# A change to a kernel

A Trainium2 kernel in raw Bass. Each change is traced through the code before it is run; then its result is given, and at the end why.

## The inputs

From the reference program:

~~~python
D_MODEL = 4096
BATCH = 1
SEQ = 256
DEPTH = 1
HEAD_DIM = 128
N_SB_HEADS = 16
N_DIL_HEADS = 16
SB_WIDTH = N_SB_HEADS * HEAD_DIM
DIL_WIDTH = N_DIL_HEADS * HEAD_DIM
MIX_WIDTH = SB_WIDTH + DIL_WIDTH
SPLIT_SIZES = (SB_WIDTH, SB_WIDTH, SB_WIDTH, SB_WIDTH, DIL_WIDTH, DIL_WIDTH, DIL_WIDTH, DIL_WIDTH)
IN_COLS = sum(SPLIT_SIZES)
SPLIT_POINTS = tuple(sum(SPLIT_SIZES[:i + 1]) for i in range(len(SPLIT_SIZES) - 1))
Q_BLOCK = 128
DIL_PAIRS = ((128, 1), (512, 4), (2048, 16))
ALIBI_MAX_BIAS = 8.0
EPS = 1e-6
kernel_name = 'hybrid_stickbreak_dilated_block'
_drawn_inputs = setup_inputs
def setup_inputs(seed: int = 0) -> dict:
    key = jax.random.key(seed)
    ks = jax.random.split(key, 10)
    x = jax.random.normal(ks[0], (BATCH, SEQ, D_MODEL), jnp.float32)
    c = jax.random.normal(ks[1], (BATCH, D_MODEL), jnp.float32)
    w_ada = jax.random.normal(ks[2], (DEPTH, D_MODEL, 3 * D_MODEL), jnp.float32) * D_MODEL ** -0.5
    b_ada = 0.01 * jax.random.normal(ks[3], (DEPTH, 3 * D_MODEL), jnp.float32)
    g_norm = 1.0 + 0.1 * jax.random.normal(ks[4], (DEPTH, D_MODEL), jnp.float32)
    w_in = jax.random.normal(ks[5], (DEPTH, D_MODEL, IN_COLS), jnp.float32) * D_MODEL ** -0.5
    g_sb = 1.0 + 0.1 * jax.random.normal(ks[6], (DEPTH, SB_WIDTH), jnp.float32)
    g_dil = 1.0 + 0.1 * jax.random.normal(ks[7], (DEPTH, DIL_WIDTH), jnp.float32)
    w_out = jax.random.normal(ks[8], (DEPTH, MIX_WIDTH, D_MODEL), jnp.float32) * MIX_WIDTH ** -0.5
    g_final = 1.0 + 0.1 * jax.random.normal(ks[9], (D_MODEL,), jnp.float32)
    return {'x': x, 'c': c, 'w_ada': w_ada, 'b_ada': b_ada, 'g_norm': g_norm,
            'w_in': w_in, 'g_sb': g_sb, 'g_dil': g_dil, 'w_out': w_out, 'g_final': g_final}
def setup_inputs(seed=0):
    import zlib
    import numpy as np
    out = dict(_drawn_inputs(seed))
    spreads = {}
    factors = {'b_ada': 4.867}
    for name, (base, spread) in spreads.items():
        noise = np.random.default_rng([zlib.crc32(name.encode()), seed]).standard_normal(out[name].shape)
        drawn = base * np.exp(spread * noise) if base else spread * noise
        out[name] = jnp.asarray(drawn.astype(out[name].dtype))
    for name, factor in factors.items():
        out[name] = (out[name] * factor).astype(out[name].dtype)
    return out
~~~

## The kernel

This version passes the check below. Parts that the changes do not touch are left out, as marked.

~~~python
from contextlib import ExitStack
import numpy as np
import concourse.bass as bass
from concourse import mybir
F32 = mybir.dt.float32
F32R = mybir.dt.float32r
BF16 = mybir.dt.bfloat16
I32 = mybir.dt.int32
ALU = mybir.AluOpType
ACT = mybir.ActivationFunctionType
AX = mybir.AxisListType
P = 128
S = 256
SB = S // P
D = 4096
KC = D // P
HEADS = 32
SB_HEADS = 16
HG = 4
# ... lines 20 to 49 stand in the diff
VW = P + 1
EPS = 1e-6
INV_SQRT_D = float(P) ** -0.5
# ... lines 53 to 63 stand in the diff
    x_rows = x.rearrange("o (s p) d -> p (o s) d", p=P)
    out_rows = out.rearrange("o (s p) d -> p (o s) d", p=P)
    ada_rows = w_ada.rearrange("l (k p) e -> (l k) p e", p=P)
    ada_tiles = w_ada.rearrange("l (t k p) e -> (l t) p k e", p=P, k=TK)
    in_tiles = w_in.rearrange("l (t k p) e -> (l t) p k e", p=P, k=TK)
    out_tiles = w_out.rearrange("l (t k p) e -> (l t) p k e", p=P, k=TK)
    with ExitStack() as ctx:
        def sb(name, shape, dt=F32):
            return ctx.enter_context(nc.sbuf_tensor(name, shape, dt))
        def sem(name):
            return ctx.enter_context(nc.semaphore(name))
        act_split = sb("act_split", [P, KC, 2 * S], F32R)
        act_t = sb("act_t", [P, KC, S])
        xnew = act_t[:, :, :].rearrange("p k s -> p (k s)").rearrange("p (s d) -> p s d", s=SB)
        ring = sb("ring", [P, RING, TILE])
        w_hi = sb("w_hi", [P, 2, TK, GW], F32R)
        w_lo = sb("w_lo", [P, 2, TK, GW], F32R)
        ada_acc = sb("ada_acc", [P, D])
        mod_acc = ada_acc[:, :].rearrange("p (j kk a e) -> p j kk a e", j=2, kk=2, a=2)
# ... lines 83 to 90 stand in the diff
        v_ones = sb("v_ones", [P, SB, HG, VW])
        attn = sb("attn", [P, 2 * HG * KEYS + 2 * KEYS + 2 * (KEYS + 2)])
        probs = attn[:, 0:HG * KEYS].rearrange("p (j c) -> p j c", j=HG)
        probs_t = attn[:, HG * KEYS:2 * HG * KEYS].rearrange("p (j c) -> p j c", j=HG)
        at = 2 * HG * KEYS
# ... lines 96 to 101 stand in the diff
        pos_n = scratch[:, KEYS:2 * KEYS].bitcast(I32)
        tmp = [scratch[:, (2 + i) * KEYS:(3 + i) * KEYS] for i in range(4)]
# ... lines 104 to 129 left out
        acc = ctx.enter_context(nc.psum_tensor("acc", [P, 4, 512], F32))
        att = ctx.enter_context(nc.psum_tensor("att", [P, 4, 512], F32))
        raw_ready = [sem(f"raw_ready{i}") for i in range(RING)]
        ring_used = sem("ring_used")
        hi_ready = sem("hi_ready")
# ... lines 135 to 143 stand in the diff
        x_ready = sem("x_ready")
        ident_ready = sem("ident_ready")
        zeroed = sem("zeroed")
# ... lines 147 to 157 left out
        mod_summed = sem("mod_summed")
# ... lines 159 to 162 left out
        ones_set = sem("ones_set")
# ... lines 164 to 188 left out
        scaled_v = sem("scaled_v")
        scaled_s = sem("scaled_s")
# ... lines 191 to 211 stand in the diff
            def tile(slot, src):
                sp.dma_start(ring[:, slot, :].rearrange("p (k e) -> p k e", k=TK), src).then_inc(raw_ready[slot], 16)
            def gate(slot, k, half):
# ... lines 215 to 253 stand in the diff
                            ng += 1
                        else:
# ... lines 256 to 262 left out
            def out_piece(v):
                sp.dma_start(g_final_row[:, :], g_final[bass.ds(v * GW, GW)].rearrange("(o e) -> o e", o=1)
                             .to_broadcast([P, GW])).then_inc(xg_ready, 16)
                sp.wait_ge(split_lo, 2 * TPU)
# ... lines 267 to 273 stand in the diff
                        if not isinstance(v, int) or v > 1:
                            sp.wait_ge(gained, v * SB - SB)
# ... lines 276 to 290 left out
        def _(pool):
            pool.memset(ident[:, :], 0.0).then_inc(ident_ready, 1)
            pool.wait_ge(ident_ready, 1)
            pool.affine_select(out=ident[:, :], in_=ident[:, :], compare_op=ALU.not_equal, fill=1.0, base=0,
                               pattern=[[-1, P]], channel_multiplier=1).then_inc(ident_ready, 1)
# ... lines 296 to 302 stand in the diff
            pool.memset(minus_half[:, :, :], -0.5).then_inc(ident_ready, 1)
            pool.wait_ge(ident_ready, 3)
            for s in range(SB):
# ... lines 306 to 312 left out
                pool.tensor_scalar(diag[:, :], ident[:, :], x_sum[:, s:s + 1], None, ALU.mult).then_inc(x_stat, 1)
            def act_lo(i, n):
                pool.wait_ge(split_hi, n + 1)
                pool.tensor_tensor(act_split[:, bass.ds(i * TK, TK), S:2 * S], act_t[:, bass.ds(i * TK, TK), :],
# ... lines 317 to 328 stand in the diff
            with pool.Fori(0, GROUPS - 1) as g:
# ... lines 330 to 337 left out
        def _(act):
# ... lines 339 to 359 left out
            def hi(slot, m, m1):
                act.activation(w_hi[:, m1, :, :].rearrange("p k e -> p (k e)"), ring[:, slot, :], ACT.Copy).then_inc(hi_ready, 1)
# ... lines 362 to 381 left out
            def take(g, t):
                if t < 2:
                    dst = (q_t, k_t)[t]
                    for j in range(HG):
# ... lines 386 to 395 stand in the diff
            def y_hi(i):
                if i == 0:
                    act.wait_ge(acc_done, OUT_ACC)
# ... lines 399 to 417 left out
            def y_job(G, j):
                act.wait_ge(y_turned, G * HG + j // 2 * 2 + 2)
                act.activation(act_t[:, bass.ds(G * HG + j, 1), :].rearrange("p o s -> p (o s)"),
                               att[:, j // 2, (j % 2) * S:(j % 2 + 1) * S], ACT.Copy,
                               scale=vec_t[:, bass.ds(G * HG + j + 2 * KC, 1)]).then_inc(y_taken, 1)
            def job(G, stick, t, n):
                if t == 0 and n < HG:
                    probs_job(G, stick, n)
# ... lines 426 to 472 stand in the diff
                    for i in range(TPU):
                        if t or i:
                            split(g, wide, t, i)
                        if t and i == 0:
                            take(g, t - 1)
# ... lines 478 to 484 stand in the diff
                group(g, False, False)
            G = GROUPS - 1
# ... lines 487 to 500 left out
            def gate_copy(v, par):
                act.wait_ge(gate_ready, v + 1)
                act.wait_ge(acc_taken, v * SB + OUT_ACC - SB)
                act.activation(gate_row[:, par, :], att[:, 2 + par, :], ACT.Copy).then_inc(gate_copied, 1)
# ... lines 505 to 511 stand in the diff
                    out_split(v, i)
# ... lines 513 to 527 left out
        def _(dve):
# ... lines 529 to 573 left out
            def lo(slot, par):
                dve.tensor_tensor(w_lo[:, par, :, :].rearrange("p k e -> p (k e)"), ring[:, slot, :],
                                  w_hi[:, par, :, :].rearrange("p k e -> p (k e)").bitcast(F32), ALU.subtract).then_inc(ring_used, 1)
            def modulate(j):
                dve.wait_ge(mod_summed, j + 1)
                dve.tensor_tensor(mod_t[:, :, :], att[:, 3, 0:2 * TK].rearrange("p (a k) -> p a k", a=2),
                                  bias_t[:, bass.ds(j, 1), :, :].rearrange("p o a k -> p (o a) k"), ALU.add).then_inc(mod_ready, 1)
                dve.wait_ge(mod_ready, j * 2 + 1)
                dve.scalar_tensor_tensor(mul_t[:, :], mod_t[:, 1, :], 1.0, vec_t[:, bass.ds(j * TK + KC, TK)],
                                         ALU.add, ALU.mult).then_inc(mod_ready, 1)
                dve.wait_ge(mod_ready, j * 2 + 2)
                for k in range(TK):
                    chunk = act_t[:, bass.ds(j * TK + k, 1), :].rearrange("p o s -> p (o s)")
                    ins = dve.tensor_scalar(chunk, chunk, mul_t[:, k:k + 1], mod_t[:, 0, k:k + 1], ALU.mult, ALU.add)
# ... lines 588 to 623 stand in the diff
            phase(PHASES - 1, 1)
            modulate(PHASES - 1)
            def gate_tile(slot, k, half):
                cols = ada_acc[:, half * (D // 2):(half + 1) * (D // 2)]
                dve.scalar_tensor_tensor(cols, ring[:, slot, :], c_t[:, bass.ds(k, 1)], cols, ALU.mult, ALU.add).then_inc(ring_used, 1)
# ... lines 629 to 647 stand in the diff
                                  ALU.mult).then_inc(acc_taken, 1)
# ... lines 649 to 670 stand in the diff
                gate_tile(n % RING, g * first[0] + first[1] + i // 2, i % 2)
            def take(g, t):
                if t < 2:
                    dst = (q_t, k_t)[t]
                    for j in range(HG):
                        dve.wait_ge(cross_ready, g * (2 * HG) + t * HG + j + 1 - 2 * HG)
                        if t == 0:
                            dve.scalar_tensor_tensor(dst[:, j, :], acc[:, j, 0:S], INV_SQRT_D, dst[:, j, :],
# ... lines 679 to 692 stand in the diff
                    dve.tensor_tensor_scan(left[:, j % 2, 0:P][:, ::-1], keep[:, j % 2, 0:P][:, ::-1],
                                           stop_mask[:, 0:P][:, ::-1], 1.0, ALU.mult, ALU.max)
                    dve.tensor_tensor_scan(left[:, j % 2, P + 1:KEYS + 1][:, ::-1], keep[:, j % 2, P:KEYS][:, ::-1],
                                           stop_mask[:, P:KEYS][:, ::-1], 1.0, ALU.mult, ALU.max).then_inc(left_ready, 1)
# ... lines 697 to 712 left out
            def variance_job(G, stick):
# ... lines 714 to 722 left out
                dve.scalar_tensor_tensor(den_sq[:, :, :], dens[:, :, :], EPS, dens[:, :, :], ALU.mult, ALU.mult).then_inc(den_step, 1)
                dve.wait_ge(den_step, n + 2)
                dve.scalar_tensor_tensor(sums[:, :, :], sums[:, :, :], 1.0 / P, den_sq[:, :, :], ALU.mult, ALU.add).then_inc(var_ready, 1)
            def norm_job(G, j):
# ... lines 727 to 734 stand in the diff
                    probs_job(G, stick, n)
# ... lines 736 to 742 left out
            def group(g, wide, stick):
                G = g - 1
                for t in range(UNITS):
                    m = 0
                    for i in range(TPU):
                        if t or i:
                            split(g, wide, t, i)
                        if t and i == 0:
# ... lines 751 to 761 stand in the diff
                group(g, False, False)
            G = GROUPS - 1
# ... lines 764 to 818 left out
        def _(pe):
# ... lines 820 to 846 left out
            def rows_tile(i, w, last, bank):
                for kk in range(TK):
                    k = i * TK + kk
                    for s in range(SB):
                        a_hi = act_split[:, k, s * P:(s + 1) * P]
                        a_lo = act_split[:, k, S + s * P:S + (s + 1) * P]
                        pe.matmul(acc[:, bank + s, :], a_hi, w_hi[:, w, kk, :], start=(k == 0), stop=False)
                        pe.matmul(acc[:, bank + s, :], a_hi, w_lo[:, w, kk, :], start=False, stop=False)
                        mm = pe.matmul(acc[:, bank + s, :], a_lo, w_hi[:, w, kk, :], start=False, stop=(k == KC - 1))
                        if last and kk == TK - 1:
                            mm.then_inc(acc_done, 1)
                if not last:
                    mm.then_inc(tile_done, 1)
            def packed_tile(i, w, first_bank, last):
                for kk in range(TK):
                    k = i * TK + kk
                    for e in range(HG):
                        dst = acc[:, first_bank + e // 2, (e % 2) * S:(e % 2 + 1) * S]
                        w_h, w_l = (a[:, w, kk, e * P:(e + 1) * P] for a in (w_hi, w_lo))
                        pe.matmul(dst, w_h, act_split[:, k, 0:S], start=(k == 0 and e % 2 == 0), stop=False, skip_group_check=True)
                        pe.matmul(dst, w_h, act_split[:, k, S:2 * S], start=False, stop=False, skip_group_check=True)
                        mm = pe.matmul(dst, w_l, act_split[:, k, 0:S], start=False, stop=(k == KC - 1), skip_group_check=True)
                        if last and kk == TK - 1 and e % 2 == 1:
                            mm.then_inc(acc_done, 1)
# ... lines 871 to 908 stand in the diff
                            mm = pe.matmul(att[:, 3, a * TK + k:a * TK + k + 1], mod_acc[:, j % 2, kk, a, k * P:(k + 1) * P],
                                           ones[:, 0:1], start=(kk == 0), stop=(kk == 1))
# ... lines 911 to 941 stand in the diff
                for j in range(HG):
                    pe.matmul(att[:, j, 0:P], q_t[:, j, 0:P], k_t[:, j, 0:P], start=True, stop=True)
                    pe.matmul(att[:, j, P:KEYS], q_t[:, j, P:S], k_t[:, j, :], start=True, stop=True).then_inc(scores_ready, 1)
# ... lines 945 to 959 left out
            def turn_y(G):
                pe.wait_ge(y_normed, G * HG + HG)
                for j in range(HG):
                    for s in range(SB):
                        mm = pe.transpose(att[:, j // 2, (j % 2) * S + s * P:(j % 2) * S + (s + 1) * P], y_nat[:, j, s, :], ident[:, :])
                    mm.then_inc(y_turned, 1)
            def group(g, wide, stick):
                unit(g, wide, 0)
                turn_probs(g - 1, stick)
# ... lines 969 to 976 stand in the diff
            with pe.Fori(1, WIDE_GROUPS) as g:
                group(g, True, True)
            with pe.Fori(WIDE_GROUPS, GROUPS) as g:
# ... lines 980 to 986 stand in the diff
                    if first and i == 5:
                        values(G)
                    if i == TPU - 1:
                        if first:
                            turn_y(G)
# ... lines 992 to 998 stand in the diff
            out_unit(0, 0, first=True)
# ... lines 1000 to 1018 left out
~~~

## The check

Each version is built for the chip and then run in the instruction-level simulator with its race detector on. The run must end, and the outputs must be finite and agree with the reference within bounds. A version can fail by a data race, a semaphore race, a deadlock, NaN or inf, wrong values, a read of memory that it has not written, or a refusal by the build. The simulator fills memory that was never written with NaN and refuses most reads of bytes that still belong to an earlier tile.

## Change 1, to the kernel above

~~~diff
--- before.py
+++ after.py
@@ -20,30 +20,40 @@
 GW = HG * P
 GROUPS = HEADS // HG
 SB_GROUPS = SB_HEADS // HG
-UNITS = 4
+PARTS = 4
+UNITS = 3
 TK = 4
 TPU = KC // TK
 TILE = TK * GW
 RING = 4
 PHASES = D // GW
 ADA_TILES = 2 * TPU
+ORDER = [("q", 0)] + [("z", G) for G in range(GROUPS)] + [("k", 0), ("v", 0)]
+Z0, NZ = 1, GROUPS
+PHASE = "a" * (ADA_TILES - len(ORDER) + 1) + "w" + "aw" * (len(ORDER) - 1)
+LAST = "wwwwgwwgwwgwwgw"
+assert PHASE.count("a") == ADA_TILES and PHASE.count("w") == LAST.count("w") == len(ORDER)
+assert len(PHASE) % RING == len(LAST) % RING == RING - 1
 FIRST_ENTRIES = ADA_TILES
-PHASE_ENTRIES = ADA_TILES + UNITS
-LAST_BASE = FIRST_ENTRIES + (PHASES - 1) * PHASE_ENTRIES
-ORDER = [0, 3, 1, 2]
-LAST = ["w", "w", "g", "w", "g", "w", "g", "g"]
-WIDE, NARROW = [3, 7, 10], [4]
+PHASE_USES = len(PHASE)
+LAST_BASE = FIRST_ENTRIES + (PHASES - 1) * (PHASE_USES + 1)
+LAST_USES = FIRST_ENTRIES + (PHASES - 1) * PHASE_USES
+SKIPPED = PHASES
+WIDE = [[2, 5, 8, 11], [2, 5, 8, 11], [2, 5, 8, 11]]
+NARROW = [[3, 8], [4], [4]]
 WIDE_GROUPS = SB_GROUPS + 1
 OUT_UNITS = D // GW
-WIDE_ENTRIES = UNITS * (TPU + len(WIDE))
-NARROW_ENTRIES = UNITS * (TPU + len(NARROW))
-PROJ_BASE = LAST_BASE + len(LAST)
+WIDE_GATES = sum(len(u) for u in WIDE)
+NARROW_GATES = sum(len(u) for u in NARROW)
+WIDE_ENTRIES = UNITS * TPU + WIDE_GATES
+NARROW_ENTRIES = UNITS * TPU + NARROW_GATES
+PROJ_BASE = LAST_BASE + len(LAST) + 1
 NARROW_BASE = PROJ_BASE + (WIDE_GROUPS - 1) * WIDE_ENTRIES
 OUT_BASE = NARROW_BASE + (GROUPS - WIDE_GROUPS) * NARROW_ENTRIES
-assert all(n % RING == 0 for n in (FIRST_ENTRIES, PHASE_ENTRIES, WIDE_ENTRIES, NARROW_ENTRIES, PROJ_BASE))
+assert all(n % RING == 0 for n in (FIRST_ENTRIES, LAST_BASE, WIDE_ENTRIES, NARROW_ENTRIES, PROJ_BASE))
 GATE_LAST = LAST.count("g") // 2
-GATE_WIDE = UNITS * len(WIDE) // 2
-GATE_NARROW = UNITS * len(NARROW) // 2
+GATE_WIDE = WIDE_GATES // 2
+GATE_NARROW = NARROW_GATES // 2
 GATE_BASE_NARROW = GATE_LAST + (WIDE_GROUPS - 1) * GATE_WIDE
 assert GATE_BASE_NARROW + (GROUPS - WIDE_GROUPS) * GATE_NARROW == KC
 KEYS = 3 * P
@@ -53,11 +63,12 @@
 SLOPES = [2.0 ** (-8.0 * (h + 1) / (HEADS - SB_HEADS)) for h in range(HEADS - SB_HEADS)]
 MASKED = -1.0e30
 WINDOW = 128
-ACC_PER_GROUP = 2 * HG + 2 * SB
-ACC_AT = [0, HG, 2 * HG, 2 * HG + SB]
+ACC_PER_GROUP = 2 * HG + SB
+ACC_AT = [0, HG, 2 * HG]
 ACC_FIRST = 2 * 3
 OUT_ACC = ACC_FIRST + (GROUPS - 1) * ACC_PER_GROUP
 TILES_FIRST = 3 * (TPU - 1)
+W_FIRST = TPU * len(ORDER)
 OUT_TILES = TILES_FIRST + (GROUPS - 1) * UNITS * (TPU - 1)
 MASK_STEPS = 14
 def build(nc, x, c, w_ada, b_ada, g_norm, w_in, g_sb, g_dil, w_out, g_final, out):
@@ -83,8 +94,7 @@
         heads_in = sb("heads_in", [P, 4, HG * S])
         q_t = heads_in[:, 0, :].rearrange("p (j s) -> p j s", j=HG)
         k_t = heads_in[:, 1, :].rearrange("p (j s) -> p j s", j=HG)
-        z_gate = heads_in[:, 2, :].rearrange("p (s e) -> p s e", s=SB)
-        z_sigma = heads_in[:, 3, :].rearrange("p (s e) -> p s e", s=SB)
+        squares = heads_in[:, 2, :].rearrange("p (s e) -> p s e", s=SB)
         y_nat = heads_in[:, 3, :].rearrange("p (j s d) -> p j s d", j=HG, s=SB)
         gate_row = heads_in[:, 0, :].rearrange("p (a e) -> p a e", a=2)
         res = heads_in[:, 1, :].rearrange("p (s e) -> p s e", s=SB)
@@ -96,6 +106,9 @@
         keep = attn[:, at:at + 2 * KEYS].rearrange("p (a c) -> p a c", a=2)
         at += 2 * KEYS
         left = attn[:, at:at + 2 * (KEYS + 2)].rearrange("p (a c) -> p a c", a=2)
+        z_sums = [heads_in[:, n, :] for n in (0, 1, 3)] + [
+            attn[:, n * HG * S:(n + 1) * HG * S] for n in range(4)] + [heads_in[:, 2, :]]
+        z_part = v_ones
         x_half = attn[:, 0:D]
         scratch = act_t[:, :, :].rearrange("p k s -> p (k s)")
         pos_t = scratch[:, 0:KEYS].bitcast(I32)
@@ -135,9 +148,11 @@
         tile_done = sem("tile_done")
         z_part_done = sem("z_part_done")
         z_part_taken = sem("z_part_taken")
+        z_summed = sem("z_summed")
+        sigma_ready = sem("sigma_ready")
+        z_ready = sem("z_ready")
         acc_done = sem("acc_done")
         cross_ready = sem("cross_ready")
-        sigma_ready = sem("sigma_ready")
         acc_taken = sem("acc_taken")
         vec_ready = sem("vec_ready")
         gate_seeded = sem("gate_seeded")
@@ -191,21 +206,35 @@
         out_done = sem("out_done")
         def acc_before(g, t):
             return g * ACC_PER_GROUP + ACC_AT[t] + ACC_FIRST - ACC_PER_GROUP
-        def gates_at(wide):
-            return WIDE if wide else NARROW
+        def gates_at(wide, t):
+            return (WIDE if wide else NARROW)[t]
+        def unit_entry(wide, t):
+            return sum(TPU + len(gates_at(wide, u)) for u in range(t))
         def weight_entry(wide, t, i):
-            per = TPU + len(gates_at(wide))
-            return t * per + [e for e in range(per) if e not in gates_at(wide)][i]
-        def group_base(g, wide):
+            return unit_entry(wide, t) + [e for e in range(2 * TPU) if e not in gates_at(wide, t)][i]
+        def group_uses(g, wide):
             if wide:
-                return g * WIDE_ENTRIES + PROJ_BASE - WIDE_ENTRIES
-            return g * NARROW_ENTRIES + NARROW_BASE - WIDE_GROUPS * NARROW_ENTRIES
+                return g * WIDE_ENTRIES + PROJ_BASE - SKIPPED - WIDE_ENTRIES
+            return g * NARROW_ENTRIES + NARROW_BASE - SKIPPED - WIDE_GROUPS * NARROW_ENTRIES
+        def freed(e):
+            return e - RING + 1 + (e < RING - 1)
+        def landed(n, skipped=SKIPPED):
+            return 16 * (n // RING + 1 - (skipped if n % RING == RING - 1 else 0))
+        def phase_wait(eng, j, e):
+            per = (PHASE_USES + 1) // RING - (e % RING == RING - 1)
+            eng.wait_ge(raw_ready[e % RING], j * (16 * per) + landed(FIRST_ENTRIES + e, 0) - 16 * per)
+        def last_wait(eng, e):
+            eng.wait_ge(raw_ready[e % RING], landed(LAST_BASE + e, PHASES - 1))
         def entry_wait(eng, g, wide, n):
             per, base = (WIDE_ENTRIES, PROJ_BASE - WIDE_ENTRIES) if wide else (
                 NARROW_ENTRIES, NARROW_BASE - WIDE_GROUPS * NARROW_ENTRIES)
-            eng.wait_ge(raw_ready[n % RING], g * (16 * per // RING) + 16 * (base // RING + n // RING + 1))
+            eng.wait_ge(raw_ready[n % RING], g * (16 * per // RING) + landed(base + n))
         def out_entry_wait(eng, v, e):
-            eng.wait_ge(raw_ready[e % RING], v * (16 * TPU // RING) + 16 * (OUT_BASE // RING + e // RING + 1))
+            eng.wait_ge(raw_ready[e % RING], v * (16 * TPU // RING) + landed(OUT_BASE + e))
+        def positions(kind, entries):
+            return [e for e, k in enumerate(entries) if k == kind]
+        def z_set(u):
+            return act_t[:, u * TK:(u + 1) * TK, :].rearrange("p k s -> p (k s)")
         block = ctx.enter_context(nc.Block())
         @block.sync
         def _(sp):
@@ -215,39 +244,39 @@
                 lo = 2 * D + half * (D // 2)
                 sp.dma_start(ring[:, slot, :], ada_rows[k, :, lo:lo + D // 2]).then_inc(raw_ready[slot], 16)
             def in_col(g_part, g_rest, t):
-                return g_part * (UNITS * SB_HEADS * P) + g_rest * GW + t * SB_HEADS * P
+                return g_part * (PARTS * SB_HEADS * P) + g_rest * GW + t * SB_HEADS * P
             for n in range(ADA_TILES):
                 if n >= RING:
                     sp.wait_ge(ring_used, n - RING + 1)
                 tile(n % RING, ada_tiles[n // 2, :, :, n % 2 * D:n % 2 * D + GW])
+            def order_col(r):
+                name, G = ORDER[r]
+                return in_col(G // SB_GROUPS, G % SB_GROUPS, "qkvz".index(name))
             with sp.Fori(1, PHASES) as j:
-                for r in range(UNITS):
-                    for a in range(TK + 1):
-                        e = r * (TK + 1) + a
-                        sp.wait_ge(ring_used, j * PHASE_ENTRIES + FIRST_ENTRIES - PHASE_ENTRIES + e - RING + 1)
-                        if a < TK:
-                            n = r * TK + a
-                            tile(e % RING, ada_tiles[n // 2, :, :, bass.ds(j * GW + n % 2 * D, GW)])
-                        else:
-                            tile(e % RING, in_tiles[j - 1, :, :, in_col(0, 0, ORDER[r]):in_col(0, 0, ORDER[r]) + GW])
-            nw = ng = 0
+                for e, kind in enumerate(PHASE):
+                    sp.wait_ge(ring_used, j * PHASE_USES + FIRST_ENTRIES - PHASE_USES + freed(e))
+                    if kind == "a":
+                        n = positions("a", PHASE).index(e)
+                        tile(e % RING, ada_tiles[n // 2, :, :, bass.ds(j * GW + n % 2 * D, GW)])
+                    else:
+                        col = order_col(positions("w", PHASE).index(e))
+                        tile(e % RING, in_tiles[j - 1, :, :, col:col + GW])
             for e, kind in enumerate(LAST):
-                sp.wait_ge(ring_used, LAST_BASE + e - RING + 1)
+                sp.wait_ge(ring_used, LAST_USES + freed(e))
                 if kind == "w":
-                    tile(e % RING, in_tiles[TPU - 1, :, :, in_col(0, 0, ORDER[nw]):in_col(0, 0, ORDER[nw]) + GW])
-                    nw += 1
+                    col = order_col(positions("w", LAST).index(e))
+                    tile(e % RING, in_tiles[TPU - 1, :, :, col:col + GW])
                 else:
-                    gate(e % RING, ng // 2, ng % 2)
-                    ng += 1
+                    n = positions("g", LAST).index(e)
+                    gate(e % RING, n // 2, n % 2)
             def group(g, wide, part, rest):
                 ng = 0
                 for t in range(UNITS):
-                    per = TPU + len(gates_at(wide))
                     i = 0
-                    for e in range(per):
-                        n = t * per + e
-                        sp.wait_ge(ring_used, group_base(g, wide) + n - RING + 1)
-                        if e in gates_at(wide):
+                    for e in range(TPU + len(gates_at(wide, t))):
+                        n = unit_entry(wide, t) + e
+                        sp.wait_ge(ring_used, group_uses(g, wide) + freed(n))
+                        if e in gates_at(wide, t):
                             first = (GATE_WIDE, GATE_LAST - GATE_WIDE) if wide else (
                                 GATE_NARROW, GATE_BASE_NARROW - WIDE_GROUPS * GATE_NARROW)
                             gate(n % RING, g * first[0] + first[1] + ng // 2, ng % 2)
@@ -267,7 +296,7 @@
                 sp.dma_start(xnew[:, :, bass.ds(v * GW, GW)], x_rows[:, :, bass.ds(v * GW, GW)]).then_inc(xg_ready, 16)
             def out_unit(v, first=False):
                 for e in range(TPU):
-                    sp.wait_ge(ring_used, v * TPU + OUT_BASE + e - RING + 1)
+                    sp.wait_ge(ring_used, v * TPU + OUT_BASE - SKIPPED + e - RING + 1)
                     sp.dma_start(ring[:, e % RING, :].rearrange("p (k e) -> p k e", k=TK),
                                  out_tiles[e, :, :, bass.ds(v * GW, GW)]).then_inc(raw_ready[e % RING], 16)
                     if e == 0 and not first:
@@ -296,7 +325,6 @@
             for a, dq in ((0, 0), (1, P), (2, 0)):
                 pool.iota(pos_t[:, a * P:(a + 1) * P], pattern=[[1, P]], base=dq, channel_multiplier=-1)
                 pool.iota(pos_n[:, a * P:(a + 1) * P], pattern=[[-1, P]], base=dq, channel_multiplier=1).then_inc(pos_ready, 1)
-            pool.memset(z_gate, 0.0).then_inc(zeroed, 1)
             pool.memset(ones[:, :], 1.0)
             for h, s in enumerate(SLOPES):
                 pool.memset(slope[:, h:h + 1], s)
@@ -317,12 +345,41 @@
                                    act_split[:, bass.ds(i * TK, TK), 0:S].bitcast(F32), ALU.subtract).then_inc(split_lo, 1)
             pool.wait_ge(x_turned, 2 * TPU)
             pool.memset(v_ones[:, :, :, P:VW], 1.0)
+            pool.memset(attn[:, 0:4 * HG * S], 0.0)
+            pool.memset(heads_in[:, :, :], 0.0).then_inc(zeroed, 1)
+            def z_adds(j, u):
+                for s in range(SB):
+                    n = (u - NZ) * SB + s + 1
+                    pool.wait_ge(z_part_taken, j * (NZ * SB) + n)
+                    if isinstance(j, int) and j == 1:
+                        pool.wait_ge(zeroed, 1)
+                    else:
+                        pool.wait_ge(z_summed, (j - 1) * (NZ * SB) + n)
+                    total = z_sums[u][:, s * GW:(s + 1) * GW]
+                    dst = z_set(u)[:, s * GW:(s + 1) * GW] if isinstance(j, int) and j == PHASES else total
+                    pool.tensor_tensor(dst.rearrange("p (j e) -> p j e", j=HG), z_part[:, s, :, 0:P],
+                                       total.rearrange("p (j e) -> p j e", j=HG), ALU.add).then_inc(z_summed, 1)
+            def z_silu(u):
+                pool.wait_ge(sigma_ready, u + 1)
+                pool.tensor_tensor(z_set(u), z_set(u), z_sums[u], ALU.mult).then_inc(z_ready, 1)
+            act_lo(0, 0)
+            for u in range(NZ):
+                z_adds(1, u)
+            with pool.Fori(2, PHASES) as j:
+                act_lo(j - 1, j - 1)
+                for u in range(NZ):
+                    z_adds(j, u)
+            act_lo(PHASES - 1, PHASES - 1)
+            pool.wait_ge(mod_summed, PHASES)
+            pool.memset(ada_acc[:, :], 0.0).then_inc(zeroed, 1)
+            for u in range(NZ):
+                z_adds(PHASES, u)
+                if u:
+                    z_silu(u - 1)
+            z_silu(NZ - 1)
+            pool.wait_ge(z_ready, NZ)
             pool.memset(left[:, :, P:P + 1], 1.0)
             pool.memset(left[:, :, KEYS + 1:KEYS + 2], 1.0).then_inc(ones_set, 1)
-            with pool.Fori(0, PHASES) as j:
-                act_lo(j, j)
-            pool.wait_ge(mod_summed, PHASES)
-            pool.memset(ada_acc[:, :], 0.0).then_inc(zeroed, 1)
             def group_rstd(g):
                 pool.wait_ge(var_ready, g + 1)
                 pool.tensor_tensor(rstd[:, :, :], sums[:, :, :], minus_half[:, :, :], ALU.pow).then_inc(rstd_ready, 1)
@@ -386,10 +443,6 @@
                         act.wait_ge(acc_done, acc_before(g, t) + j + 1)
                         act.activation(dst[:, j, :], acc[:, j, S:2 * S], ACT.Copy,
                                        scale=(INV_SQRT_D, 1.0)[t]).then_inc(cross_ready, 1)
-                elif t == 3:
-                    for s in range(SB):
-                        act.wait_ge(acc_done, acc_before(g, t) + s + 1)
-                        act.activation(z_gate[:, s, :], acc[:, 2 + s, :], ACT.Sigmoid).then_inc(sigma_ready, 1)
             def h_hi(j):
                 act.wait_ge(h_ready, j + 1)
                 act.activation(act_split[:, bass.ds(j * TK, TK), 0:S], act_t[:, bass.ds(j * TK, TK), :], ACT.Copy).then_inc(split_hi, 1)
@@ -426,47 +479,60 @@
                 elif t == 2 and n < 2:
                     square_job(G, 2 * n)
                     square_job(G, 2 * n + 1)
-                elif t == 3 and n < HG:
-                    y_job(G, n)
-            def phase_split(j, r):
-                m = r % 2
-                if r == 0 and (not isinstance(j, int) or j > 1):
-                    act.wait_ge(tile_done, j * 3 - 4)
-                elif r == 1 and (not isinstance(j, int) or j > 1):
-                    act.wait_ge(tile_done, j * 3 - 3)
-                elif r == 2 and not (isinstance(j, int) and j == PHASES):
-                    act.wait_ge(tile_done, j * 3 - 2)
-                elif r == 2:
-                    act.wait_ge(acc_done, 2)
-                elif r == 3:
-                    act.wait_ge(z_part_done, j * SB)
+                elif t == 2 and n == TPU - 2:
+                    for h in range(HG):
+                        y_job(G, h)
+            def multiplied(j, r):
+                if ORDER[r][0] == "z":
+                    act.wait_ge(z_part_done, j * (NZ * SB) + (r - Z0 + 1 - NZ) * SB)
+                    return
+                n = "qkv".index(ORDER[r][0]) + 1
                 if isinstance(j, int) and j == PHASES:
-                    n = [e for e, kind in enumerate(LAST) if kind == "w"][r]
-                    act.wait_ge(raw_ready[n % RING], 16 * ((LAST_BASE + n) // RING + 1))
-                    hi(n % RING, r, m)
+                    act.wait_ge(acc_done, 2 * n)
                 else:
-                    e = r * (TK + 1) + TK
-                    act.wait_ge(raw_ready[e % RING], j * (16 * PHASE_ENTRIES // RING)
-                                + 16 * ((FIRST_ENTRIES - PHASE_ENTRIES + e) // RING + 1))
-                    hi(e % RING, r, m)
-            h_hi(0)
-            for r in range(UNITS):
-                phase_split(1, r)
-            with act.Fori(2, PHASES) as j:
+                    act.wait_ge(tile_done, j * 3 + n - 3)
+            def z_take(j, u, s):
+                n = (u - NZ) * SB + s + 1
+                act.wait_ge(z_part_done, j * (NZ * SB) + n)
+                if not isinstance(j, int) or j > 1 or u:
+                    act.wait_ge(z_summed, j * (NZ * SB) + n - SB)
+                act.activation(z_part[:, s, :, 0:P], att[:, 2 + s, :].rearrange("p (j e) -> p j e", j=HG),
+                               ACT.Copy).then_inc(z_part_taken, 1)
+            def phase(j, par):
                 h_hi(j - 1)
-                for r in range(UNITS):
-                    phase_split(j, r)
-            h_hi(PHASES - 1)
+                for r in range(len(ORDER)):
+                    if 0 <= r - 2 - Z0 < NZ:
+                        z_take(j, r - 2 - Z0, 0)
+                    if r >= 2:
+                        multiplied(j, r - 2)
+                    elif not isinstance(j, int) or j > 1:
+                        multiplied(j - 1, len(ORDER) + r - 2)
+                    if isinstance(j, int) and j == PHASES:
+                        e = positions("w", LAST)[r]
+                        last_wait(act, e)
+                    else:
+                        e = positions("w", PHASE)[r]
+                        phase_wait(act, j, e)
+                    hi(e % RING, r, (r + 1 + par) % 2)
+                    if 0 <= r - 2 - Z0 < NZ:
+                        z_take(j, r - 2 - Z0, 1)
+                    if isinstance(j, int) and j == PHASES and 0 <= r - 3 - Z0 < NZ:
+                        z_sigma(r - 3 - Z0)
+            def z_sigma(u):
+                act.wait_ge(z_summed, (NZ * (PHASES - 1) + u + 1) * SB)
+                act.activation(z_sums[u], z_set(u), ACT.Sigmoid).then_inc(sigma_ready, 1)
+            phase(1, 1)
+            with act.Fori(1, PHASES // 2) as i:
+                phase(i * 2, 0)
+                phase(i * 2 + 1, 1)
             act.wait_ge(zeroed, 2)
             act.dma_start(ada_acc[0:1, :], b_ada[:, 2 * D:3 * D]).then_inc(gate_seeded, 16)
-            for r in range(UNITS):
-                phase_split(PHASES, r)
+            phase(PHASES, 0)
             act.wait_ge(acc_done, 4)
-            act.wait_ge(raw_ready[0], 16 * (PROJ_BASE // RING + 1))
+            act.wait_ge(raw_ready[0], landed(PROJ_BASE))
             hi(0, 0, 0)
-            act.wait_ge(z_part_taken, SB * TPU)
-            for s in range(SB):
-                act.activation(z_sigma[:, s, :], z_gate[:, s, :], ACT.Sigmoid).then_inc(sigma_ready, 1)
+            z_sigma(NZ - 1)
+            act.wait_ge(ones_set, 1)
             def group(g, wide, stick):
                 G = g - 1
                 for t in range(UNITS):
@@ -478,7 +544,6 @@
                         if i >= 1:
                             job(G, stick, t, i - 1)
                 split(g, wide, 0, 0, ahead=True)
-                take(g, 3)
             with act.Fori(1, WIDE_GROUPS) as g:
                 group(g, True, True)
             with act.Fori(WIDE_GROUPS, GROUPS) as g:
@@ -505,7 +570,7 @@
             def square_res(v):
                 for s in range(SB):
                     act.wait_ge(res_ready, v * SB + s + 1)
-                    act.activation(z_gate[:, s, :], res[:, s, :], ACT.Square,
+                    act.activation(squares[:, s, :], res[:, s, :], ACT.Square,
                                    accum_out=out_sums[:, s, bass.ds(v, 1)]).then_inc(res_squared, 1)
             def out_unit(v, par):
                 for i in range(TPU):
@@ -588,36 +653,30 @@
                 ins.then_inc(h_ready, 1)
             def split(g, wide, t, i, ahead=False):
                 m = UNITS * TPU if ahead else t * TPU + i
-                dve.wait_ge(hi_ready, g * (UNITS * TPU) + m + 1)
+                dve.wait_ge(hi_ready, g * (UNITS * TPU) + W_FIRST - UNITS * TPU + m + 1)
                 n = (WIDE_ENTRIES if wide else NARROW_ENTRIES) if ahead else weight_entry(wide, t, i)
                 lo(n % RING, i % 2)
-            def z_part(j):
-                for s in range(SB):
-                    dve.wait_ge(z_part_done, j * SB + s + 1 - SB)
-                    dve.tensor_tensor(z_gate[:, s, :], att[:, 2 + s, :], z_gate[:, s, :], ALU.add).then_inc(z_part_taken, 1)
             for n in range(ADA_TILES):
                 dve.wait_ge(raw_ready[n % RING], 16 * (n // RING + 1))
                 if n >= 2:
                     dve.wait_ge(ring_used, n - 1)
                 ada(n % RING, 0, 0, n)
             dve.wait_ge(x_copied, 2 * TPU)
-            dve.wait_ge(zeroed, 1)
             def phase(j, par):
-                for r in range(UNITS):
-                    for a in range(TK):
-                        e = r * (TK + 1) + a
-                        n = r * TK + a
-                        dve.wait_ge(raw_ready[e % RING], j * (16 * PHASE_ENTRIES // RING)
-                                    + 16 * ((FIRST_ENTRIES - PHASE_ENTRIES + e) // RING + 1))
+                n = r = 0
+                for e, kind in enumerate(PHASE):
+                    if kind == "a":
+                        phase_wait(dve, j, e)
                         if n >= 2:
-                            dve.wait_ge(ring_used, j * PHASE_ENTRIES + FIRST_ENTRIES - PHASE_ENTRIES + e - 1)
+                            dve.wait_ge(ring_used, j * PHASE_USES + FIRST_ENTRIES - PHASE_USES + e - 1)
                         ada(e % RING, j, par, n)
-                    if r == 0:
-                        modulate(j - 1)
-                    dve.wait_ge(hi_ready, j * UNITS + r + 1 - UNITS)
-                    lo((r * (TK + 1) + TK) % RING, r % 2)
-                    if r == 2:
-                        z_part(j)
+                        n += 1
+                        if n == 4:
+                            modulate(j - 1)
+                    else:
+                        dve.wait_ge(hi_ready, j * len(ORDER) + r + 1 - len(ORDER))
+                        lo(e % RING, (r + 1 + par) % 2)
+                        r += 1
             with dve.Fori(0, (PHASES - 1) // 2) as i:
                 phase(i * 2 + 1, 1)
                 phase(i * 2 + 2, 0)
@@ -629,19 +688,18 @@
             nw = ng = 0
             for e, kind in enumerate(LAST):
                 if kind == "w":
-                    dve.wait_ge(hi_ready, (PHASES - 1) * UNITS + nw + 1)
-                    lo(e % RING, nw % 2)
+                    dve.wait_ge(hi_ready, (PHASES - 1) * len(ORDER) + nw + 1)
+                    lo(e % RING, (nw + 1) % 2)
                     nw += 1
-                    if nw == 3:
-                        z_part(PHASES)
                 else:
                     if ng == 0:
                         dve.wait_ge(gate_seeded, 16)
                     if ng >= 2:
-                        dve.wait_ge(ring_used, LAST_BASE + e - 1)
-                    dve.wait_ge(raw_ready[e % RING], 16 * ((LAST_BASE + e) // RING + 1))
+                        dve.wait_ge(ring_used, LAST_USES + e - 1)
+                    last_wait(dve, e)
                     gate_tile(e % RING, ng // 2, ng % 2)
                     ng += 1
+            dve.wait_ge(z_ready, 2)
             dve.wait_ge(acc_done, 2)
             for b in range(2):
                 dve.tensor_scalar(q_t[:, 2 * b:2 * b + 2, :].rearrange("p j s -> p (j s)"), acc[:, b, :], INV_SQRT_D, None,
@@ -649,22 +707,18 @@
             dve.wait_ge(acc_done, 4)
             for b in range(2):
                 dve.tensor_copy(k_t[:, 2 * b:2 * b + 2, :].rearrange("p j s -> p (j s)"), acc[:, 2 + b, :]).then_inc(acc_taken, 1)
-            dve.wait_ge(hi_ready, UNITS * TPU + 1)
+            dve.wait_ge(hi_ready, W_FIRST + 1)
             lo(0, 0)
             dve.wait_ge(ones_set, 1)
             for s in range(SB):
                 dve.wait_ge(acc_done, 4 + s + 1)
                 dve.tensor_copy(v_ones[:, s, :, 0:P], att[:, s, :].rearrange("p (j e) -> p j e", j=HG)).then_inc(acc_taken, 1)
-            for s in range(SB):
-                dve.wait_ge(sigma_ready, s + 1)
-                dve.tensor_tensor(z_gate[:, s, :], z_gate[:, s, :], z_sigma[:, s, :], ALU.mult)
             def out_split(v, i):
-                dve.wait_ge(hi_ready, v * TPU + GROUPS * UNITS * TPU + i + 1)
+                dve.wait_ge(hi_ready, v * TPU + W_FIRST + (GROUPS - 1) * UNITS * TPU + i + 1)
                 lo(i % RING, i % 2)
             def gate(g, wide, t, m):
-                per = TPU + len(gates_at(wide))
-                n = t * per + gates_at(wide)[m]
-                i = t * len(gates_at(wide)) + m
+                n = unit_entry(wide, t) + gates_at(wide, t)[m]
+                i = sum(len(gates_at(wide, u)) for u in range(t)) + m
                 entry_wait(dve, g, wide, n)
                 first = (GATE_WIDE, GATE_LAST - GATE_WIDE) if wide else (
                     GATE_NARROW, GATE_BASE_NARROW - WIDE_GROUPS * GATE_NARROW)
@@ -679,14 +733,10 @@
                                                      ALU.mult, ALU.add).then_inc(acc_taken, 1)
                         else:
                             dve.tensor_tensor(dst[:, j, :], acc[:, j, 0:S], dst[:, j, :], ALU.add).then_inc(acc_taken, 1)
-                elif t == 2:
+                else:
                     for s in range(SB):
                         dve.wait_ge(acc_done, acc_before(g, t) + s + 1)
                         dve.tensor_copy(v_ones[:, s, :, 0:P], acc[:, s, :].rearrange("p (j e) -> p j e", j=HG)).then_inc(acc_taken, 1)
-                else:
-                    for s in range(SB):
-                        dve.wait_ge(sigma_ready, g * SB + s + 1)
-                        dve.tensor_tensor(z_gate[:, s, :], acc[:, 2 + s, :], z_gate[:, s, :], ALU.mult).then_inc(acc_taken, 1)
             def probs_job(G, stick, j):
                 if stick:
                     dve.wait_ge(keep_ready, G * HG + j + 1)
@@ -727,8 +777,10 @@
                 if j == 0:
                     dve.wait_ge(rstd_ready, G + 1)
                 for s in range(SB):
+                    at = s * GW + j * P
+                    z = act_t[:, bass.ds(G * TK + at // S, 1), at % S:at % S + P].rearrange("p o e -> p (o e)")
                     ins = dve.scalar_tensor_tensor(y_nat[:, j, s, :], att[:, j, s * VW:s * VW + P], rstd[:, j, s:s + 1],
-                                                   z_gate[:, s, j * P:(j + 1) * P], ALU.mult, ALU.mult)
+                                                   z, ALU.mult, ALU.mult)
                 ins.then_inc(y_normed, 1)
             def job(G, stick, t, n):
                 if t == 0 and n < HG:
@@ -751,11 +803,12 @@
                             take(g, t - 1)
                         if i >= 1:
                             job(G, stick, t, i - 1)
-                        while m < len(gates_at(wide)) and (i == TPU - 1 or weight_entry(wide, 0, i + 1) > gates_at(wide)[m]):
+                        while m < len(gates_at(wide, t)) and (
+                                i == TPU - 1 or weight_entry(wide, t, i + 1) > unit_entry(wide, t) + gates_at(wide, t)[m]):
                             gate(g, wide, t, m)
                             m += 1
                 split(g, wide, 0, 0, ahead=True)
-                take(g, 3)
+                take(g, 2)
             with dve.Fori(1, WIDE_GROUPS) as g:
                 group(g, True, True)
             with dve.Fori(WIDE_GROUPS, GROUPS) as g:
@@ -871,38 +924,39 @@
                 if not last:
                     mm.then_inc(tile_done, 1)
             def phase_tile(j, r):
-                i = j - 1
+                i, w = j - 1, (j + r + 1) % 2
                 if j < PHASES:
-                    pe.wait_ge(ring_used, FIRST_ENTRIES + (j - 1) * PHASE_ENTRIES + r * (TK + 1) + TK + 1)
+                    pe.wait_ge(ring_used, FIRST_ENTRIES + (j - 1) * PHASE_USES + positions("w", PHASE)[r] + 1)
                 else:
-                    pe.wait_ge(ring_used, LAST_BASE + [e for e, kind in enumerate(LAST) if kind == "w"][r] + 1)
+                    pe.wait_ge(ring_used, LAST_USES + positions("w", LAST)[r] + 1)
                 if r == 0:
                     pe.wait_ge(split_lo, j)
-                t = ORDER[r]
-                if t < 2:
-                    packed_tile(i, r % 2, 2 * t, i == TPU - 1)
+                t = ORDER[r][0]
+                if t in "qk":
+                    packed_tile(i, w, 2 * "qk".index(t), i == TPU - 1)
                     return
-                for kk in range(TK):
-                    k = i * TK + kk
-                    for s in range(SB):
+                for s in range(SB):
+                    if t == "z" and (j > 1 or r > Z0):
+                        pe.wait_ge(z_part_taken, ((j - 1) * NZ + r - Z0 - 1) * SB + s + 1)
+                    for kk in range(TK):
+                        k = i * TK + kk
                         a_hi = act_split[:, k, s * P:(s + 1) * P]
                         a_lo = act_split[:, k, S + s * P:S + (s + 1) * P]
-                        dst = att[:, 2 * (t - 2) + s, :]
-                        begin, end = (k == 0, k == KC - 1) if t == 2 else (kk == 0, kk == TK - 1)
-                        pe.matmul(dst, a_hi, w_hi[:, r % 2, kk, :], start=begin, stop=False)
-                        pe.matmul(dst, a_hi, w_lo[:, r % 2, kk, :], start=False, stop=False)
-                        mm = pe.matmul(dst, a_lo, w_hi[:, r % 2, kk, :], start=False, stop=end)
-                        if kk == TK - 1 and t == 3:
-                            mm.then_inc(z_part_done, 1)
-                        elif kk == TK - 1 and i == TPU - 1:
-                            mm.then_inc(acc_done, 1)
-                if t == 2 and i < TPU - 1:
+                        dst = att[:, (2 if t == "z" else 0) + s, :]
+                        begin, end = (k == 0, k == KC - 1) if t == "v" else (kk == 0, kk == TK - 1)
+                        pe.matmul(dst, a_hi, w_hi[:, w, kk, :], start=begin, stop=False)
+                        pe.matmul(dst, a_hi, w_lo[:, w, kk, :], start=False, stop=False)
+                        mm = pe.matmul(dst, a_lo, w_hi[:, w, kk, :], start=False, stop=end)
+                    if t == "z":
+                        mm.then_inc(z_part_done, 1)
+                    elif i == TPU - 1:
+                        mm.then_inc(acc_done, 1)
+                if t == "v" and i < TPU - 1:
                     mm.then_inc(tile_done, 1)
             def column_sums(j):
-                end = FIRST_ENTRIES if j == 0 else FIRST_ENTRIES + (j - 1) * PHASE_ENTRIES + PHASE_ENTRIES - 1
-                pe.wait_ge(ring_used, end)
+                pe.wait_ge(ring_used, FIRST_ENTRIES + (j * PHASE_USES - 1 if j else 0))
                 if j:
-                    pe.wait_ge(z_part_taken, j * SB)
+                    pe.wait_ge(z_part_taken, j * NZ * SB)
                 for a in range(2):
                     for k in range(TK):
                         for kk in range(2):
@@ -911,31 +965,31 @@
                 mm.then_inc(mod_summed, 1)
             column_sums(0)
             for j in range(1, PHASES):
-                for r in range(UNITS - 1):
+                for r in range(len(ORDER) - 1):
                     phase_tile(j, r)
                 column_sums(j)
-                phase_tile(j, UNITS - 1)
-            for r in range(UNITS):
+                phase_tile(j, len(ORDER) - 1)
+            for r in range(len(ORDER)):
                 phase_tile(PHASES, r)
             def unit(g, wide, t):
                 if t == 0:
                     pe.wait_ge(acc_taken, acc_before(g, 0))
                 elif t == 1:
                     pe.wait_ge(acc_taken, acc_before(g, 1))
-                elif t == 2:
+                else:
                     pe.wait_ge(acc_taken, acc_before(g, 1) + SB)
-                elif t == 3:
-                    pe.wait_ge(acc_taken, acc_before(g, 2))
                 for i in range(TPU):
-                    pe.wait_ge(ring_used, group_base(g, wide) + weight_entry(wide, t, i) + 1)
+                    if t == 2 and i == TPU - 1:
+                        turn_y(g - 1)
+                    pe.wait_ge(ring_used, group_uses(g, wide) + weight_entry(wide, t, i) + 1)
                     if t < 2:
                         turned_tile(i, i % 2, i == TPU - 1)
                     else:
-                        rows_tile(i, i % 2, i == TPU - 1, 2 * (t - 2))
+                        rows_tile(i, i % 2, i == TPU - 1, 0)
             def scores(g):
                 if isinstance(g, int):
                     pe.wait_ge(acc_taken, ACC_FIRST)
-                    pe.wait_ge(z_part_taken, SB * TPU)
+                    pe.wait_ge(z_part_taken, NZ * SB * PHASES)
                 else:
                     pe.wait_ge(acc_taken, acc_before(g, 2))
                     pe.wait_ge(y_taken, g * HG)
@@ -969,8 +1023,6 @@
                 unit(g, wide, 1)
                 values(g - 1)
                 unit(g, wide, 2)
-                turn_y(g - 1)
-                unit(g, wide, 3)
                 scores(g)
             scores(0)
             pe.wait_ge(ones_set, 1)
@@ -980,7 +1032,7 @@
                 group(g, False, False)
             G = GROUPS - 1
             def out_unit(v, par, first=False):
-                pe.wait_ge(acc_taken, v * SB + OUT_ACC - SB)
+                pe.wait_ge(acc_taken, OUT_ACC if first else v * SB + OUT_ACC - SB)
                 for i in range(TPU):
                     if first and i == 4:
                         turn_probs(G, False)
@@ -992,7 +1044,7 @@
                         else:
                             pe.wait_ge(gate_copied, v - 1) if not isinstance(v, int) or v > 1 else None
                         pe.matmul(att[:, 2 + par, :], ones[:, :], ada_acc[:, bass.ds(v * GW, GW)], start=True, stop=True).then_inc(gate_ready, 1)
-                    pe.wait_ge(ring_used, v * TPU + OUT_BASE + i + 1)
+                    pe.wait_ge(ring_used, v * TPU + OUT_BASE - SKIPPED + i + 1)
                     if first:
                         pe.wait_ge(split_lo, TPU + i + 1)
                     rows_tile(i, i % 2, i == TPU - 1, 2 * par)
~~~

### Trace

1. The hunks in order.
 - Constants: `PARTS = 4`, `UNITS = 3`, an 11-item `ORDER`, `PHASE`, `LAST`, skipped ring entries, per-unit gate lists.
 - `ACC_PER_GROUP`, `ACC_AT`, `W_FIRST`: bases for `acc_done`, `acc_taken`, `hi_ready`.
 - `z_gate`/`z_sigma` go. `squares`, `z_sums` (over `heads_in` and `attn`), and `z_part = v_ones` come.
 - Semaphores `z_summed`, `z_ready` are new; `sigma_ready` moves.
 - Helpers `freed`, `landed`, `phase_wait`, `last_wait`, `z_set` (slices of `act_t`).
 - Sync queue: new streams into `ring`, waits on `ring_used`.
 - GpSimd: zeroing of `attn` and `heads_in`, `z_adds`, `z_silu`, and the order of `act_lo`, the `ada_acc` memset and the `left` memsets.
 - ScalarE: `phase`, `z_take`, `z_sigma`, and a moved `h_hi`.
 - VectorE: `phase`, the `LAST` loop, and `norm_job` reading z from `act_t`.
 - TensorE: `phase_tile` with z in `att` banks 2 and 3, `column_sums`, `unit`, `turn_y`, `out_unit`.

2. Constants. `ORDER` holds 1 + 8 + 2 = 11. `PHASE` is 6 "a", one "w" and ten "aw": 27 entries, 16 "a", 11 "w", 27 % 4 = 3. `LAST` has 15 entries, 11 "w" and 4 "g", 15 % 4 = 3. `LAST_BASE` = 16 + 7·28 = 212, `LAST_USES` = 16 + 7·27 = 205, `PROJ_BASE` = 228, `SKIPPED` = 8, so group 1 starts at use 220 = 205 + 15. Wide gates are 12 (36 entries), narrow 4 (28 entries). `GATE_LAST` = 2, and 2 + 4·6 + 3·2 = 32 = `KC`. Every assert holds.

3. Does a ring slot get overwritten too early across a skip? Entry 0 of phase 2 takes slot 0, last held by entry 24, use −3 relative to the phase, so −2 uses are needed, and `freed(0)` = −2. Entry 2 needs 0 and `freed(2)` = 0. Entry 3 follows entry 23, and `freed(3)` = 0 is more than enough. A middle entry such as 13 needs 10, which is `freed(13)`. This closes with `return e - RING + 1 + (e < RING - 1)`.

4. Are the `raw_ready` counts right? A phase loads 7 entries into slots 0–2 and 6 into slot 3. `phase_wait` has `per` = 7 or 6; phase 1, entry 6 gives 16·(22//4 + 1) = 96, the sixth load of slot 2. `last_wait` subtracts 7 for slot 3: entry 3 gives 16·(215//4 + 1 − 7) = 752, and slot 3 has had 4 + 7·6 = 46 loads, so the 47th is 752. Correct.

5. Do the weight buffers agree across engines? Phase 1: ScalarE and VectorE use `(r + 1 + par) % 2` with par 1, 0 for r = 0; TensorE uses `(j + r + 1) % 2` = 0. Phase 2 gives 1 on all three, and phase 8 gives 1 against `(nw + 1) % 2` = 1. Eleven items per phase keep the alternation. Reuse waits in `multiplied`: phase 1, r = 3 asks for z0, `z_part_done` 16 + (1 − 8)·2 = 2, correct. Phase 2, r = 0 asks `multiplied(1, 9)`, `tile_done` 3 + 2 − 3 = 2, q and k of phase 1, correct.

6. Can z partials be lost? Item N = (j − 1)·16 + 2u + s + 1. `z_take` waits `z_part_done` N and, except at the first u, `z_summed` N − 2, so `z_part[:, s]` is free. `z_adds` waits `z_part_taken` N and `z_summed` N − 16, the earlier write of that sum. Phase 1 waits `zeroed` 1, after the memsets of `attn` and `heads_in`. TensorE waits `z_part_taken` 15 and 16 before z0 of phase 2, so the z partials of phase 1 in banks 2 and 3 have been read. `column_sums(j)` waits `j * NZ * SB` before it uses bank 3. These close.

7. Do phases 1 to 7 make progress? ScalarE `phase(j)` opens with `h_hi(j - 1)`, raising `split_hi` to j. GpSimd runs `act_lo(j - 1, j - 1)`, waiting `split_hi` j, then the sixteen adds of phase j. VectorE runs `modulate(j - 1)` after four "a" tiles, on `mod_summed` j. TensorE's `column_sums(j)` needs all uses of phase j but its last, 16 + 27j − 1, and all z items taken. ScalarE's last hi waits only on z7 and its own load. No cycle up to the end of phase 7.

8. The hand-over from phase 7 to phase 8. Which increments exist when ScalarE leaves its loop? `with act.Fori(1, PHASES // 2) as i:` covers i = 1, 2, 3, thus j = 2 to 7. Together with `phase(1, 1)`, the calls are `h_hi(0)` to `h_hi(6)`, one `.then_inc(split_hi, 1)` each: `split_hi` = 7.
 The next ScalarE line is `act.wait_ge(zeroed, 2)`, then the seed DMA, then `phase(PHASES, 0)`, whose first statement is `h_hi(j - 1)`, that is `h_hi(7)`, which would bring `split_hi` to 8.

9. Who raises `zeroed` to 2? GpSimd raises it to 1 with `pool.memset(heads_in[:, :, :], 0.0).then_inc(zeroed, 1)`. The second increment is `pool.memset(ada_acc[:, :], 0.0).then_inc(zeroed, 1)`. Ahead of it on that queue stand `act_lo(PHASES - 1, PHASES - 1)` and then `pool.wait_ge(mod_summed, PHASES)`. `act_lo` starts with `pool.wait_ge(split_hi, n + 1)`, with n = 7, so it asks for `split_hi` 8.
 ScalarE therefore waits for `zeroed` 2 while `split_hi` is 7, and GpSimd waits for `split_hi` 8 while `zeroed` is 1. Each increment lies behind the other's wait.

10. Could another increment break it? The other printed producers of `split_hi` and `zeroed` offer none: the old version raised `zeroed` by its `z_gate` memset and its `ada_acc` memset, and the diff replaces the first by the `heads_in` memset. The output-stage splits come much later on ScalarE's queue. Lines 306–312, 329–359 and 399–417 are partly left out, but an additional early `zeroed` would have let the old `act.wait_ge(zeroed, 2)` pass before `ada_acc` was cleared. The old ScalarE code called `h_hi(PHASES - 1)` before the `zeroed` wait; the diff removes that line and the call now sits inside the last phase. Queues wait in program order: the Trainium skill says each engine has its own instruction stream, synchronised only by semaphores, so neither wait is bypassed.

11. What the others do then: VectorE reaches the last phase and waits on `hi_ready` 78 or `gate_seeded`; TensorE's `phase_tile(8, 0)` waits on `ring_used` and then `split_lo` 8. All stop.

12. Remaining places, briefly. `left[:, :, P:P + 1]` at column 3968 of `attn` lies inside `z_sums[6]` (3072–4095), but its memset follows `pool.wait_ge(z_ready, NZ)`. The silu products land in `act_t` during phase 8, never reached. New GpSimd operands are all SBUF; `att` is read by ScalarE, which may read PSUM. No build refusal is seen.

13. Weighing: the cycle of steps 8 and 9 occurs on every schedule, after seven phases whose orders closed above. The forecast is a hang between ScalarE's `zeroed` wait and GpSimd's `split_hi` wait.

Verdict before the run: it deadlocks (chance of passing: 3 in 100).

### Result

The version deadlocked.

~~~text
DeadlockException: Deadlock detected!
simulate(): machine quiescent with 11 timeline(s) still parked — deadlock:
  Core 0: PL waits for ACT, ACT waits for PL.
  The program has branches, so an instruction said to be still to come may never run.
  Core 0: PL is stuck at I-1429 (TensorTensor, kernel.py:344): split_hi (Sem134) is 7 and must be >= 8. ACT I-1978 (Activation, kernel.py:448) would add 1, but comes 1 instruction after I-1976, where ACT is stuck; 8 more instructions would add to it.
  Core 0: ACT is stuck at I-1976 (DMACopy, kernel.py:529): zeroed (Sem119) is 1 and must be >= 2. PL I-1431 (Memset, kernel.py:374) would add 1, but comes 1 instruction after I-1429, where PL is stuck.
  Core 0: SP is stuck at I-312 (DMACopy, kernel.py:245): ring_used (Sem104) is 205 and must be >= 206. DVE I-3978 (TensorTensor, kernel.py:640) would add 1, but DVE is stuck at it; 110 more instructions would add to it.
  Core 0: DVE is stuck at I-3978 (TensorTensor, kernel.py:640): hi_ready (Sem105) is 77 and must be >= 78. ACT I-1981 (Activation, k
~~~

## Trying a fix

Steps 8 and 9 found it: ACT is stuck at the seed DMA with `zeroed` 1 of 2, PL at `act_lo` with `split_hi` 7 of 8. A repair must put `h_hi(PHASES - 1)` ahead of the `zeroed` wait. Moving the wait and the DMA behind `h_hi` inside `phase` does so and leaves every count unchanged.

~~~diff
--- before.py
+++ after.py
@@ -501,4 +501,7 @@
             def phase(j, par):
                 h_hi(j - 1)
+                if isinstance(j, int) and j == PHASES:
+                    act.wait_ge(zeroed, 2)
+                    act.dma_start(ada_acc[0:1, :], b_ada[:, 2 * D:3 * D]).then_inc(gate_seeded, 16)
                 for r in range(len(ORDER)):
                     if 0 <= r - 2 - Z0 < NZ:
@@ -526,6 +529,4 @@
                 phase(i * 2, 0)
                 phase(i * 2 + 1, 1)
-            act.wait_ge(zeroed, 2)
-            act.dma_start(ada_acc[0:1, :], b_ada[:, 2 * D:3 * D]).then_inc(gate_seeded, 16)
             phase(PHASES, 0)
             act.wait_ge(acc_done, 4)
~~~

`h_hi(7)` needs only `h_ready` 8 from `modulate(7)`, so `split_hi` reaches 8, GpSimd clears `ada_acc`, `zeroed` reaches 2 and the seed DMA goes out before the first gate tile. No semaphore total or buffer changes. The risk is a second fault hidden in phase 8 or the three-unit groups, which the run never reached: the z sums over `attn` and `act_t`, the moved `turn_y`, and waits in left-out lines. The printed counts there close, so a pass is more likely than not. Chance of passing: 76 in 100.

The patched version passed the check.

The run confirms that the cycle is gone and that phase 8 and the three-unit groups pass in the simulator; the patched version was not run on a chip. The patch cures the fault and keeps the rest of the change. The text before the run was too strict in one point: a repair need not put `h_hi(PHASES - 1)` ahead of the `zeroed` wait. By the printed waits, GpSimd could instead clear `ada_acc` ahead of `act_lo(PHASES - 1, PHASES - 1)`, because `mod_summed` 8 does not need `split_hi` 8 (not run).

## Why change 1 failed

An engine's wait must not stand ahead of an increment that the awaited engine needs first. The code's semaphore counts decide this, with the statement of the Trainium skill's overview page that each engine has its own instruction stream and synchronises through semaphores. In the earlier kernel the separate call `h_hi(PHASES - 1)` before the wait protected the same line. A chip would hang as well (not run).

The trace in hindsight. Steps 8 and 9 decided it; step 10 rightly traced the lost protection to the removed `h_hi(PHASES - 1)`.

Step 11 is right about VectorE: it stopped on `hi_ready` 78, 7·11 + 1. Steps 4 and 5, recounted, hold: 46 loads then 752, and parity 1 on all three engines in phase 8.

Step 10 leaned partly on left-out lines, and argued around them; the result settles that no other increment came. Two steps are loose, without bearing on the hang: step 6's exception at the first u holds in phase 1 alone, and in step 7 the `z_take` just ahead of ScalarE's last hi also waits on `z_summed`. The passing run of the patched version supports the checks of steps 3 to 7 in the simulator: it leaves their counts and buffers as they were.

To carry over. When a call that raises a semaphore is moved into a later routine, check every wait left in front of that routine for an increment that, on the other engine's queue, stands behind a wait for the moved call's count.
